# A change to a kernel

A Trainium2 kernel in raw Bass. Each change is traced through the code before it is run; then its result is given, and at the end why.

## The inputs

From the reference program:

~~~python
D_MODEL = 1024
BATCH = 1
SEQ = 512
DEPTH = 2
F_WIDTH = D_MODEL
F_GROUP_DIM = 128
F_GROUPS = F_WIDTH // F_GROUP_DIM
RET_HEADS = 4
RET_DK = D_MODEL // RET_HEADS
RET_DV = D_MODEL // RET_HEADS
RET_QK = RET_HEADS * RET_DK
RET_V = RET_HEADS * RET_DV
CHUNK = 128
ROPE_BASE = 10000.0
DECAY_OFFSET_FWD = 0.0
DECAY_OFFSET_BWD = 0.5
D_FF = 2816
CONV_WIDTH = 3
N_MOD = 6
EPS = 1e-6
IN_SIZES = (F_WIDTH, RET_QK, RET_QK, RET_V, RET_V, D_MODEL, D_MODEL)
D_IN = F_WIDTH + 2 * RET_QK + 2 * RET_V + 2 * D_MODEL
DEPTH_2 = 1
CTX_LEN = 256
GRID_W = 64
N_MOD_2 = 9
M_HEADS = 4
M_HD = 128
M_W = M_HEADS * M_HD
CONV_W = 3
POOL_WINDOWS = (2, 4, 8, 16)
POOL_GROUPS = len(POOL_WINDOWS)
POOL_W = 512
POOL_GW = POOL_W // POOL_GROUPS
MIX_W = M_W + POOL_W
M_COLS = 3 * M_W + 4 * M_HEADS
IN_COLS = M_COLS + POOL_W
_drawn_inputs = setup_inputs
def setup_inputs(seed=0):
    out = dict(first_inputs(seed))
    for name, value in second_inputs(seed + 1).items():
        if name != "x":
            out[name + "_2"] = value
    return out
def setup_inputs(seed=0):
    import zlib
    import numpy as np
    out = dict(_drawn_inputs(seed))
    spreads = {}
    factors = {'norm1_g': 6.387,
     'norm2_g': 5.009,
     'conv_b': 5.343,
     'conv_b_2': 3.691,
     'i_bias_2': 8.0,
     'head_norm_2': 4.978}
    for name, (base, spread) in spreads.items():
        noise = np.random.default_rng([zlib.crc32(name.encode()), seed]).standard_normal(out[name].shape)
        drawn = base * np.exp(spread * noise) if base else spread * noise
        out[name] = __import__('jax').numpy.asarray(drawn.astype(out[name].dtype))
    for name, factor in factors.items():
        out[name] = (out[name] * factor).astype(out[name].dtype)
    return out
~~~

## The kernel

This version passes the check below. Parts that the changes do not touch are left out, as marked.

~~~python
from contextlib import ExitStack
import numpy as np
import concourse.bass as bass
from concourse import mybir
F32 = mybir.dt.float32
F32R = mybir.dt.float32r
ALU = mybir.AluOpType
ACT = mybir.ActivationFunctionType
S = 512
C = 256
D = 1024
DT = 8
FF = 2816
NH = 4
EPS = 1e-6
GATE_ROWS = 36
NS = 4
NW = 3
AHEAD = 2
NSLOT = 18
# ... lines 21 to 34 left out
        self.chunks = []
        self.values = {}
        self.places = {}
        self.upto = {}
class Signal:
    def __init__(self, name, sem, plan, step=1):
        self.name, self.sem, self.step, self.n = name, sem, step, 0
# ... lines 42 to 44 left out
    def up(self, *names):
        self.n += self.step
        for name in names:
            self.value[name] = self.n
        return self.step
    def at(self, name):
        return 1 if self.dry else self.value[name]
class Lane:
# ... lines 53 to 55 left out
    def wait_ge(self, signal, *name):
        value = signal.at(name)
        if self.passed.get(signal.name, 0) < value:
            self.passed[signal.name] = value
            self.e.wait_ge(signal.sem, value)
class Ring:
# ... lines 62 to 66 left out
    def wait(self, lane, i):
        if self.freed[i] is not None:
            signal, was = self.freed[i]
            lane.wait_ge(signal, *was)
    def hand(self, i, signal, *freed):
        self.freed[i] = (signal, freed)
    def take(self, lane, name, signal, *freed):
        i = self.n % self.size
        self.n += 1
        self.wait(lane, i)
        before = self.freed[i]
        self.freed[i] = (signal, freed)
        self.place[name] = i, before and (before[0].name, before[1])
        return i
# ... lines 81 to 85 left out
    def of(self, *name):
        return self.place[name][0] if name in self.place else 0
    def before(self, *name):
        return self.place[name][1] if name in self.place else None
class Walk:
    def __init__(self, load=None, work=None):
        self.load, self.work = load, work
        self.n, self.d, self.done = 16, 0, {("ada", 0, 0), ("ada", 0, 1)}
# ... lines 94 to 115 left out
        for _ in range(2 if self.d == 0 else 1):
# ... lines 117 to 120 left out
    def tick(self):
        if self.whole and self.n < len(MODS) and self.vectors(self.n) == 1:
            self.step()
        else:
            self.half_step()
        self.ticks += 1
        some, of = self.pace
        if self.ticks * some // of > (self.ticks - 1) * some // of:
            self.advance()
# ... lines 130 to 135 left out
def program(nc, ws, wm, xT, cT, params, cond, consts, sel_d, out, plan):
    dry, chunks, upto = plan.dry, plan.chunks, plan.upto
    signals = {}
    ctx = ExitStack()
    with ctx:
        def signal(name, step=1):
            signals[name] = Signal(name, ctx.enter_context(nc.semaphore(f"s_{name}")), plan, step)
            return signals[name]
        def sb(name, shape, dt=F32, stack=None):
            return (stack or ctx).enter_context(nc.sbuf_tensor(name, shape, dt))
# ... lines 146 to 152 stand in the diff
        par_in, cond_in, idn_in, dft_in, c_in, rope_in, sel_in, mask_in, stored = (
            signal(n, 16) for n in ("par", "cond", "idn", "dft", "c", "rope", "sel", "mask", "out"))
        stage = sb("stage", [128, NS, 1024])
        WH = sb("WH", [128, NW, 1024], F32R)
        WL = sb("WL", [128, NW, 1024], F32R)
        HH = sb("HH", [128, DT, S], F32R)
        HL = sb("HL", [128, DT, S], F32R)
        GH = sb("GH", [128, NSLOT, S], F32R)
        GL = sb("GL", [128, NSLOT, S], F32R)
        GHf = GH[:, :, :].rearrange("p a b -> p (a b)")
        GLf = GL[:, :, :].rearrange("p a b -> p (a b)")
        X = sb("X", [128, DT, S])
        Z = sb("Z", [128, DT, S])
# ... lines 166 to 187 left out
        CH = sb("CH", [128, 256], F32R, stack=st1)
        CL = sb("CL", [128, 256], F32R, stack=st1)
# ... lines 190 to 204 left out
        sd = Ring("sd", 3, plan)
        sw = Ring("sw", 5, plan)
        sn = Ring("sn", 2, plan)
        def SA(*name):
            return SCR[:, sa.of(*name), :]
        def SD(*name):
            return SCR[:, 4 + sd.of(*name), :]
# ... lines 212 to 215 left out
        def bank(*name):
            return PS[banks.of(*name)]
        def par(name, i, n=1):
            return PAR[:, PCOLS[name] + i:PCOLS[name] + i + n]
        def slot(i, n=S):
# ... lines 221 to 234 left out
        def mod_buffer(m):
            b = m % 6 if m < 16 else m % 2
            return b, MST[:, b, :] if b < 2 else Z[:, 2 * (b - 2):2 * (b - 1), :].rearrange("p a b -> p (a b)")
# ... lines 238 to 244 left out
        def keys(h, c):
            a = h * 768 + c * 128
            return (UH[:, a:a + 128], UL[:, a:a + 128]) if c < 2 else \
                (GH[:, 13, (c - 2) * 128:(c - 1) * 128], GL[:, 13, (c - 2) * 128:(c - 1) * 128])
        def maximum(h, d):
# ... lines 250 to 258 stand in the diff
        for w in range(3):
            SCORES["qk", 0, w] = n
            n += 1
        SCORES["sc", 0, 0] = n
        n += 1
# ... lines 264 to 282 left out
        def tensor(e):
            pe = Lane(e)
            cur = {"n": -1, "used": 8}
            def block(*specs):
                if cur["used"] + len(specs) > 8:
                    cur["n"] += 1
                    cur["used"] = 0
                    if dry:
                        chunks.append([])
                    pe.wait_ge(wlo, "w", cur["n"])
                if dry:
                    chunks[cur["n"]].extend(specs)
                a = cur["used"] * 128
                cur["used"] += len(specs)
                b = cur["used"] * 128
# ... lines 298 to 307 stand in the diff
                    upto[name] = cur["n"]
            def done(inst, *names):
                inst.then_inc(mm.sem, mm.up(*names))
                for name in names:
                    upto[name] = cur["n"]
            def take_bank(name, freed_by, *freed):
                return PS[banks.take(pe, name, freed_by, *freed)]
            def lin(name, nk, spec, mov, o, ready=None, bg=True):
                for k in range(nk):
                    if ready:
                        pe.wait_ge(lo, *ready(k))
                    wh, wl = block(spec(k))
                    inst = mm3(o, wh, wl, *mov(k), k == 0, k == nk - 1)
                    if k == nk - 1:
                        ended(inst, name)
                    elif cur["used"] == 8:
                        ended(inst)
                if bg:
                    walk.tick()
            def lin2(names, specs, mov, outs, norm):
                close()
                for k in range(8):
                    mh, ml = mov(k)
                    blocks = [block(*[spec(k) for spec in specs])]
                    pairs = [(blocks[0][0][:, a:a + 128], blocks[0][1][:, a:a + 128]) for a in (0, 128)]
                    pe.wait_ge(hi, "h", norm, k)
# ... lines 334 to 344 left out
            def several(names, spec, mov, tiles, norm):
                close()
                for k in range(8):
                    mh, ml = mov(k)
                    parts = []
                    for i in range(len(names)):
                        wh, wl = block(spec(i, k))
                        parts.append((wh, wl, cur["n"], cur["used"] == 8))
                    upto[(norm, k)] = cur["n"]
                    pe.wait_ge(hi, "h", norm, k)
# ... lines 355 to 399 left out
            def rms_last(k, n, freed_by, *freed):
                pe.wait_ge(power, k)
# ... lines 402 to 404 left out
                done(inst, ("bc", k))
                stat["free"] = (freed_by, freed)
            def token_mix(l):
# ... lines 408 to 414 left out
                warm(4)
                def channel_dft(g):
                    p = take_bank(("cd", l, g), lo, "cd", l, g)
                    pe.wait_ge(dv, "zero", l)
                    pe.wait_ge(lo, "dft")
# ... lines 420 to 431 stand in the diff
                    lin((what, l, n), 8, lambda k: ("w_in", l, k * 128, (base + n) * 128), hx, p[:, :])
                early = EARLY[l]
                tiles = [take_bank(("u", l, g), ev, "u", l, g) for g in range(early)]
                several([("u", l, g) for g in range(early)], lambda g, k: ("w_in", l, k * 128, g * 128), hx, tiles, ("n1", l))
                for j in range(8):
                    g = early + j
                    if g < 8:
                        p = take_bank(("u", l, g), ev, "u", l, g)
                        lin(("u", l, g), 8, lambda k: ("w_in", l, k * 128, g * 128), hx, p[:, :])
                    else:
# ... lines 442 to 467 stand in the diff
                            p = take_bank(("qk", l, h, w, t), dv, "ropeB", l, h, w, 1)
                            lin(("qk", l, h, w, t), 8, lambda k: ("w_in", l, k * 128, (base + t) * 128), hx, p[:, :])
                def part_b(h, first=None, second=None):
                    close()
                    v = [take_bank(("v", l, h, t), lo, "v", l, h, t) for t in range(4)]
                    for k in range(8):
                        wh, wl = block(*[("w_in", l, k * 128, (24 + 2 * h + c) * 128) for c in range(2)])
                        for t in range(4):
                            mh, ml = HH[:, k, t * 128:t * 128 + 128], HL[:, k, t * 128:t * 128 + 128]
                            inst = mm3(v[t][:, 0:256], mh, ml, wh, wl, k == 0, k == 7)
                        if k == 7:
                            ended(inst, ("v", l, h))
                        elif cur["used"] == 8:
                            ended(inst)
# ... lines 482 to 498 left out
                def part_d(h):
                    pe.wait_ge(lo, "v", l, h, 3)
                    for t in range(2):
                        p = take_bank(("y", l, h, t), dv, "y", l, h, t)
                        for jt in range(4):
                            a = (jt % 2) * 256 + t * 128
                            pe.wait_ge(plo, "s", l, h, jt)
# ... lines 506 to 548 left out
                def up(c):
                    p = take_bank(("up", l, c), dv, "up", l, c)
                    lin(("up", l, c), 8, lambda k: ("ffn_up", l, k * 128, c * 128), hx, p[:, :])
# ... lines 552 to 660 left out
            for k in range(8):
                wh, wl = block(*[("w_in2", 0, k * 128, 512 + q * 128) for q in range(4)])
                upto["v2x", k] = cur["n"]
                for c in range(2, 6):
                    at = slice((c - 2) * 128, (c - 1) * 128)
# ... lines 666 to 676 left out
            for k in range(8):
                wh, wl = block(("gate", 0, k * 128, 0))
# ... lines 679 to 681 left out
            for h in range(NH):
                px = take_bank(("ux", h), dv, "ux", h)
                pc = take_bank(("uc", h), dv, "uc", h)
                for k in range(8):
                    wh, wl = block(("w_in2", 0, k * 128, h * 128))
# ... lines 687 to 694 left out
            for k in range(8):
                wh, wl = block(*[("w_in2", 0, k * 128, 512 + q * 128) for q in range(4)])
# ... lines 697 to 703 left out
            def columns_of_gates():
# ... lines 705 to 707 left out
                for c in range(10):
                    src = T3[:, c * 128:c * 128 + 128] if c < 6 else T1[:, (c - 4) * 128:(c - 3) * 128]
# ... lines 710 to 718 left out
            for k in range(8):
                wh, wl = block(*[("w_in2", 0, k * 128, 1552 + q * 128) for q in range(4)])
# ... lines 721 to 753 left out
            def sums(h, c):
# ... lines 755 to 765 left out
                for d in range(2):
# ... lines 767 to 770 left out
                    pe.wait_ge(plo, "e", h, c, d)
                    mm3(PS[2 * (h % 2) + d][:, a:b], *va, eh, el, c == 0, c == 5)
                    e.matmul(DEN[0:2, a:b], ROW[:, d, :], eh, start=c == 0 and d == 0, stop=False, skip_group_check=True)
                    inst = e.matmul(DEN[0:2, a:b], ROW[:, d, :], el, start=False, stop=c == 5 and d == 1,
                                    skip_group_check=True)
# ... lines 776 to 796 left out
            def pool_mean(g):
# ... lines 798 to 800 left out
                for t in range(4):
                    ph, pl = block(*[("poolm", g, t * 128, q * 128) for q in range(4)])
# ... lines 803 to 808 left out
            def pool_out(g):
                p = PS[banks.put(pe, 2 + g % 2, ("po", g), lo, "po", g)]
                pe.wait_ge(lo, "pm", g)
                wh, wl = block(("pool_w", g, 0, 0))
# ... lines 813 to 828 left out
            for h in range(NH):
                more = h + 1 < NH
# ... lines 831 to 854 left out
            def early_tile(nn):
# ... lines 856 to 860 left out
                for k in (0, 1, 2, 4, 5, 6, 7):
                    pe.wait_ge(lo, *(("po", k - 4) if k > 3 else ("mix", k)))
                    wh, wl = block(("w_out2", 0, k * 128, nn * 128))
# ... lines 864 to 874 left out
            for nn in range(4):
                pe.wait_ge(lo, "mix", 3)
                wh, wl = block(("w_out2", 0, 3 * 128, nn * 128))
# ... lines 878 to 886 left out
            for _ in ada_out(1, 0, S, 4):
                pass
            warm(40)
            for _ in ada_norm(2, 0, S, 4):
# ... lines 891 to 893 left out
            for _ in ada_out(2, 0, S, 4):
                pass
        def scalar(e):
            act = Lane(e)
            at = {"w": 0}
            def weights(name=None, ahead=AHEAD):
                want = -1 if name is None else upto.get(name, -1)
# ... lines 901 to 910 stand in the diff
                act.wait_ge(*mod_freed(mod_before(m)))
                e.dma_start(w, wm[m]).then_inc(modl[b].sem, modl[b].up(("m", m)))
            def mod_work(m, d):
                which, l, v, d = MODS[m]
                if which == "cond":
# ... lines 916 to 920 left out
            def high(dst, src, *name, **more):
                e.activation(dst, src, ACT.Identity if "bias" in more else ACT.Copy, **more).then_inc(hi.sem, hi.up(name))
            def take(name, freed_by, *freed):
                return SCR[:, sa.take(act, name, freed_by, *freed), :]
            def square(k, t, src, n, first=False):
                if first:
                    if k in FIRST_SQUARE:
                        act.wait_ge(mm, "ss", FIRST_SQUARE[k])
                    e.activation(SSQ[:, 0:n], src, ACT.Square).then_inc(sq.sem, sq.up(("sq", k, t)))
                else:
                    T = take(("sq", k, t), *((mm, "ss", k) if k in IN_TURN and t == (1 if k[0] == "r" else 7) else added_by(k, t)))
                    e.activation(T[:, 0:n], src, ACT.Square).then_inc(sq.sem, sq.up(("sq", k, t)))
# ... lines 933 to 938 left out
            def token_mix(l):
# ... lines 940 to 942 left out
                if l == 0:
                    weights(ahead=AHEAD)
# ... lines 945 to 947 left out
                for t in range(DT):
                    affine_one(k, t, S, hx, lambda t: MOD[:, l, t:t + 1])
                    weights((k, t), ahead=1)
                if l == 0:
                    mod_load(16)
                    act.wait_ge(dft_in, "dft")
                    high(CH[:, :], DFTF, "dft")
# ... lines 955 to 961 stand in the diff
                def copy_u(g):
                    U = take(("U", l, g), dv, "fold", l, g)
                    act.wait_ge(mm, "u", l, g)
                    e.activation(U, bank("u", l, g)[:, :], ACT.Copy).then_inc(ev.sem, ev.up(("u", l, g)))
                def fold_high(g):
                    uh = folded(g)[0]
                    W = SD("fold", l, g)
                    act.wait_ge(dv, "fold", l, g)
                    if g > 1:
                        act.wait_ge(mm, "cd", l, g - 2)
# ... lines 972 to 974 left out
                    high(uh[:, 0:256], W[:, 0:256], "uf0", l, g)
                    high(uh[:, 257:512], W[:, 257:512], "uf1", l, g)
                    high(uh[:, 512:513], W[:, 256:257], "uf2", l, g)
                def gate(what, n):
# ... lines 979 to 984 left out
                    e.activation(T, bank(what, l, n)[:, :], ACT.Sigmoid).then_inc(ev.sem, ev.up((what, l, n)))
# ... lines 986 to 991 left out
                for j in range(8):
                    g = early + j
                    if g < 8:
                        weights(("u", l, g))
                        walk.tick()
                        copy_u(g)
                    else:
                        gate("gf", g - 8)
# ... lines 1000 to 1014 stand in the diff
                            weights(("qk", l, h, w, t))
                            walk.tick()
                        for half in range(2):
                            act.wait_ge(dv, "rot", l, h, w, half)
                            act.wait_ge(mm, *(("s", l, h - 1, 3) if h else ("yf", l, 7)))
                            high(GH[:, 2 * w + half, :], SD("ropeA", l, h, w, half), "qk", l, h, w, half)
                def part_b(h, first=None, second=None):
# ... lines 1022 to 1025 left out
                    for q in range(2):
                        J = take(("junk", l, h, q), ev, "vs", l, h, 2 * q + 1)
# ... lines 1028 to 1034 left out
                        act.wait_ge(mm, *(("y", l, h - 1, 1) if h else ("yf", l, 7)))
# ... lines 1036 to 1039 left out
                    for t in range(2):
# ... lines 1041 to 1044 left out
                        e.activation(T, bank("g", l, h, t)[:, :], ACT.Silu).then_inc(ev.sem, ev.up(("g", l, h, t)))
                def part_c(h):
                    for jt in range(4):
                        act.wait_ge(dv, "s", l, h, jt)
                        act.wait_ge(mm, *(("y", l, h - 1, 1) if h else ("yf", l, 7)))
# ... lines 1050 to 1057 left out
                def part_e(h):
                    for t in range(2):
                        act.wait_ge(dv, "yn", l, h, t)
                        act.wait_ge(mm, "yf", l, 7)
# ... lines 1062 to 1088 left out
            def conv_ffn(l):
# ... lines 1090 to 1092 left out
                act.wait_ge(mm, "yr", l, 7)
# ... lines 1094 to 1169 left out
            def swiglu(who, f, half, n, zt):
                for jj in range(11):
# ... lines 1172 to 1176 left out
                    e.activation(T, bank("sa", who, half, jj)[:, 0:n], ACT.Silu).then_inc(ev.sem, ev.up(("sa", who, half, jj)))
# ... lines 1178 to 1183 left out
                for nn in range(8):
                    weights(("sd", who, half, nn))
                    walk.tick()
                    act.wait_ge(mm, "sd", who, half, nn)
                    if half == 0:
                        if who == "c" and nn == 0:
                            act.wait_ge(modv, "m", len(MODS) - 1)
                        e.activation(zt(nn), bank("sd", who, 0, nn)[:, 0:n], ACT.Copy).then_inc(ev.sem, ev.up(("sd", who, 0, nn)))
                    else:
                        act.wait_ge(dv, "sd", who, 1, nn)
# ... lines 1194 to 1225 left out
            def output_gate(h):
                act.wait_ge(mm, "og", h)
                e.activation(Z[:, h, :], bank("og", h)[:, :], ACT.Sigmoid).then_inc(ev.sem, ev.up(("og", h)))
# ... lines 1229 to 1271 left out
            def running_max(h, d):
                act.wait_ge(mm, "mx", h, d)
                act.wait_ge(padd, "out+", ("ao", 0, 0), 6)
                e.activation(maximum(h, d), STAT[:, :], ACT.Copy).then_inc(ev.sem, ev.up(("mx", h, d)))
# ... lines 1276 to 1290 left out
            def exponents(h, c):
                for d in range(2):
# ... lines 1293 to 1295 left out
                    src = maximum(h, d)[:, a:b]
# ... lines 1297 to 1300 left out
                    before = sw.before("e", h, c, d)
                    if before:
                        act.wait_ge(signals[before[0]], *before[1])
# ... lines 1304 to 1326 left out
            def normalize(h, d):
                act.wait_ge(mm, "nb", h, d)
                T = SCR[:, 5 + sn.take(act, ("dn", h, d), *((lo, "mix", h) if d == 0 else (dv, "hh", h))), :]
                e.activation(T, STAT[:, :], ACT.Copy).then_inc(ev.sem, ev.up(("nb", h, d)))
# ... lines 1331 to 1368 left out
            for h in range(NH):
                more = h + 1 < NH
# ... lines 1371 to 1394 left out
            for nn in range(8):
# ... lines 1396 to 1400 left out
                e.activation(Z[:, nn, :], PS[WOB[nn]][:, :], ACT.Copy).then_inc(ev.sem, ev.up(("wo", nn)))
                act.wait_ge(ev, "wo", nn)
                square(("ao", 1, 0), nn, Z[:, nn, :], S, first=nn == 0)
            for _ in ada_out(1, 0, S, xx, (2, 0)):
                pass
            act.wait_ge(mm, "wo", 7)
            for _ in ada_norm(2, 0, S, hx):
# ... lines 1408 to 1410 left out
            for _ in ada_out(2, 0, S, xx, None):
                pass
        def vector(e):
            dve = Lane(e)
            at = {"w": 0}
            def weights(name=None, ahead=AHEAD):
                want = -1 if name is None else upto.get(name, -1)
# ... lines 1418 to 1425 stand in the diff
                if which == "cond":
                    return
                b, w = mod_buffer(m)
                if which == "ada":
                    dve.wait_ge(ev, "silu")
# ... lines 1431 to 1442 left out
                for i, (a, b, products) in enumerate(parts):
                    if i:
                        dve.wait_ge(modv, "m", m, d, 0)
                    e.tensor_tensor_reduce(out=products, in0=a, in1=b, scale=1.0, scalar=res if i else bias, op0=ALU.mult,
                                           op1=ALU.add, accum_out=res).then_inc(
                                               modv.sem, modv.up(("m", m), ("m", m, d, i), (which, l, v)))
            walk = Walk(work=mod_work)
            def made(inst, *name):
                inst.then_inc(dv.sem, dv.up(name))
            def take(name, freed_by, *freed):
                return SCR[:, 4 + sd.take(dve, name, freed_by, *freed), :]
            def low(dst, src, high_part, *name):
                dve.wait_ge(hi, *name)
                e.tensor_tensor(dst, src, high_part.bitcast(F32), ALU.subtract).then_inc(lo.sem, lo.up(name))
            def low_of(dst, src, high_part, scalar, op, *name):
                dve.wait_ge(hi, *name)
                e.scalar_tensor_tensor(out=dst, in0=src, scalar=scalar, in1=high_part.bitcast(F32), op0=op,
                                       op1=ALU.subtract).then_inc(lo.sem, lo.up(name))
            def add_square(k, t, n):
# ... lines 1462 to 1465 left out
                e.tensor_tensor(SSQ[:, 0:n], SSQ[:, 0:n], SA("sq", k, t)[:, 0:n], ALU.add).then_inc(
                    ssq.sem, ssq.up(("sum", k, t)))
            def rms_first(k, n):
                nt = n // 128
                dve.wait_ge(mm, "ss", k)
                if NORMS.index(k):
                    dve.wait_ge(power, NORMS[NORMS.index(k) - 1])
# ... lines 1473 to 1497 left out
            def token_mix(l):
# ... lines 1499 to 1511 left out
                else:
# ... lines 1513 to 1520 left out
                    for t in range(DT):
# ... lines 1522 to 1525 left out
                        made(e.scalar_tensor_tensor(out=AB[:, t:t + 1], in0=MOD[:, 0, 8 + t:9 + t], scalar=1.0,
                                                    in1=par("n1", t), op0=ALU.add, op1=ALU.mult), "ab", k, t)
# ... lines 1528 to 1530 left out
                        weights((k, t), ahead=1)
                        next(steps)
                if l == 0:
                    low(CL[:, :], DFTF, CH[:, :], "dft")
                else:
# ... lines 1536 to 1547 stand in the diff
                def fold(g):
                    U = SA("U", l, g)
                    W = take(("fold", l, g), lo, "uf", l, g)
                    dve.wait_ge(ev, "u", l, g)
                    e.tensor_tensor(W[:, 1:256], U[:, 1:256], U[:, 511:256:-1], ALU.add)
                    e.tensor_tensor(W[:, 257:512], U[:, 1:256], U[:, 511:256:-1], ALU.subtract)
                    made(e.tensor_copy(W[:, 0:512:256], U[:, 0:512:256]), "fold", l, g)
                def fold_low(g):
                    uh, ul = folded(g)
                    W = SD("fold", l, g)
                    dve.wait_ge(dv, "zero", l)
                    low(ul[:, 0:256], W[:, 0:256], uh[:, 0:256], "uf0", l, g)
                    low(ul[:, 257:512], W[:, 257:512], uh[:, 257:512], "uf1", l, g)
                    dve.wait_ge(hi, "uf2", l, g)
                    e.tensor_tensor(ul[:, 512:513], W[:, 256:257], uh[:, 512:513].bitcast(F32), ALU.subtract).then_inc(
                        lo.sem, lo.up(("uf", l, g)))
                def gate(what, n):
                    weights((what, l, n))
                    walk.tick()
# ... lines 1567 to 1570 left out
                for j in range(8):
                    g = early + j
                    if g < 8:
                        weights(("u", l, g))
                        walk.tick()
                    else:
                        gate("gf", g - 8)
                    if j + 2 < 8:
                        fold(j + 2)
# ... lines 1580 to 1596 stand in the diff
                            weights(("qk", l, h, w, t))
                            walk.tick()
                        p0, p1 = (bank("qk", l, h, w, t) for t in range(2))
                        dve.wait_ge(rope_in, "rope")
                        for half in range(2):
                            A = take(("ropeA", l, h, w, half), lo, "qk", l, h, w, half)
                            B = take(("ropeB", l, h, w, half), dv, "rot", l, h, w, half)
                            ca, cb = (0, 1) if half == 0 else (1, 0)
                            dve.wait_ge(mm, "qk", l, h, w, 1)
                            made(e.tensor_tensor(A, p0[:, :], ROPE[ca], ALU.mult), "ropeA", l, h, w, half)
                            made(e.tensor_tensor(B, p1[:, :], ROPE[cb], ALU.mult), "ropeB", l, h, w, half)
                            dve.wait_ge(dv, "ropeB", l, h, w, half)
                            made(e.tensor_tensor(A, A, B, ALU.subtract if half == 0 else ALU.add), "rot", l, h, w, half)
                            low(GL[:, 2 * w + half, :], A, GH[:, 2 * w + half, :], "qk", l, h, w, half)
# ... lines 1611 to 1664 left out
                for n in range(8):
# ... lines 1666 to 1670 left out
                    dve.wait_ge(mm, "yr", l, n)
                    dve.wait_ge(ev, "gr", l, n)
                    made(e.tensor_tensor(T, bank("yr", l, n)[:, :], T, ALU.mult), "yr", l, n)
                    dve.wait_ge(dv, "yr", l, n)
# ... lines 1675 to 1686 left out
            def conv_ffn(l):
# ... lines 1688 to 1699 left out
                for half in range(2):
                    for jj in range(11):
# ... lines 1702 to 1716 left out
                        A, B = SA("up", l, j0), SA("up", l, 22 + j0)
# ... lines 1718 to 1796 left out
            def swiglu(who, f, half, n, zt):
# ... lines 1798 to 1809 left out
                for nn in range(8):
                    weights(("sd", who, half, nn))
                    walk.tick()
                    if half:
                        z = zt(nn)
                        dve.wait_ge(mm, "sd", who, 1, nn)
                        dve.wait_ge(ev, "sd", who, 0, nn)
                        made(e.tensor_tensor(z, bank("sd", who, 1, nn)[:, 0:n], z, ALU.add), "sd", who, 1, nn)
# ... lines 1818 to 1973 left out
            def normalize(h, d):
# ... lines 1975 to 1978 left out
                if d:
                    A = SN("dn", h, 0)
                    dve.wait_ge(dv, "nrm", h, 1)
                    made(e.tensor_tensor(A, A, T, ALU.add), "hh", h)
            def head_norm(h):
                A = SN("dn", h, 0)
# ... lines 1985 to 2010 left out
            for h in range(NH):
                more = h + 1 < NH
# ... lines 2013 to 2051 left out
        def gpsimd(e):
            pool = Lane(e)
            def root(k, n):
# ... lines 2055 to 2059 left out
                e.tensor_tensor(V4[:, 4:4 + nt], V4[:, 0:nt], HM[:, 0:nt], ALU.pow).then_inc(power.sem, power.up((k,)))
            def add_square(k, t):
# ... lines 2062 to 2065 left out
                e.tensor_tensor(SSQ[:, :], SSQ[:, :], SA("sq", k, t), ALU.add).then_inc(pssq.sem, pssq.up(("sum", k, t)))
            def out(j, col, n, xt):
                k = ("ao", j, col)
                root(k, n)
                for t in range(0, DT, 2):
                    T = SD("out", k, t)[:, 0:n]
                    pool.wait_ge(dv, "out", k, t)
                    e.tensor_tensor(xt(t), xt(t), T, ALU.add).then_inc(padd.sem, padd.up(("out+", k, t)))
            def low(dst, src, high_part, *name):
                pool.wait_ge(hi, *name)
                e.tensor_tensor(dst, src, high_part.bitcast(F32), ALU.subtract).then_inc(plo.sem, plo.up(name))
# ... lines 2077 to 2084 stand in the diff
                    if h + 1 < NH:
                        scores_low(l, h + 1)
                root(("n2", l), S)
            root(("an", 0, 1), C)
            root(("fin",), S)
            for t in range(1, DT, 2):
# ... lines 2091 to 2110 left out
        def sync(e):
# ... lines 2112 to 2118 left out
            def load(i):
                if i >= NS:
                    sp.wait_ge(wlo, "w", i - NS)
                e.dma_start(stage[:, i % NS, :], ws[i]).then_inc(landed[i % NS].sem, landed[i % NS].up(("w", i)))
# ... lines 2123 to 2134 left out
            e.dma_start(DFTF, consts[:, 128:384]).then_inc(dft_in.sem, dft_in.up(("dft",)))
# ... lines 2136 to 2173 left out
        block = ctx.enter_context(nc.Block())
# ... lines 2175 to 2179 left out
def constants():
# ... lines 2181 to 2185 left out
    c[:, 256:384] = np.sin(ang) / 256
    inv = np.float32(10000.0) ** (-np.arange(128, dtype=np.float32) / np.float32(128))
    ang = (np.arange(512, dtype=np.float32)[None, :] * inv.astype(np.float32)[:, None]).astype(np.float64)
    c[:, 384:896] = np.cos(ang)
    c[:, 896:1408] = np.sin(ang)
    d = np.arange(896)[None, :] - 384 - np.arange(128)[:, None]
    for h in range(4):
        gf = 1 - 2.0 ** -(5.0 + h)
        gb = 1 - 2.0 ** -(5.5 + h)
        c[:, 1408 + h * 896:1408 + (h + 1) * 896] = np.where(d >= 0, gf ** np.abs(d), gb ** np.abs(d)) / 16
    c[:, 4992:5120] = np.where(i[:, None] <= i[None, :], 0, 1e4)
    c[:, 5120:5248] = np.where(i[:, None] >= i[None, :], 0, 1e4)
    sel = np.zeros((GATE_ROWS, 8, 128), np.float32)
    for d2 in range(2):
        for h in range(4):
# ... lines 2201 to 2210 stand in the diff
            m = np.zeros((n, n))
            lo, hi = win // 2, win - 1 - win // 2
            for t in range(n):
                a, b = max(t - lo, 0), min(t + hi, n - 1)
                m[t, a:b + 1] = 1.0 / (b - a + 1)
            return m
        poolm[g] = (np.kron(mean(8), mean(64)) - np.eye(512)).T
    return c, sel.reshape(GATE_ROWS, 1024), dft.astype(np.float32), poolm.astype(np.float32)
def kernel(x, c, norm1_g, norm2_g, ada_w, ada_b, w_in, w_fourier, w_ret, w_out, ffn_up, conv_w, conv_b,
# ... lines 2220 to 2224 left out
    A = lambda a: np.ascontiguousarray(a)
    consts, sel, dft, poolm = constants()
# ... lines 2227 to 2231 left out
    def put(name, a, at=0):
        a = A(a)
        P[:, PCOLS[name] + at:PCOLS[name] + at + a.shape[1]] = a
    cols = lambda a: A(a).reshape(-1, 128).T
# ... lines 2236 to 2239 left out
    put("bmod", np.repeat(cols(b_mod_2), 2, axis=1))
# ... lines 2241 to 2243 left out
    put("cb", cols(conv_b))
    put("cw2", cols(conv_w_2))
    put("cb2", cols(conv_b_2))
    put("hn", cols(head_norm_2))
    put("ps", cols(pool_scale_2))
# ... lines 2249 to 2255 stand in the diff
    def build(plan):
        nc = bacc.Bacc("TRN2", target_bir_lowering=False, num_devices=1, dynamic_dma_scratch_size=1024)
        n = len(plan.chunks) or 1024
        ins = {"ws": (n, 128, 1024), "wm": (len(MODS), 128, 1024), "cond": (128, 1024), "xT": (8, 128, S), "cT": (8, 128, C), "params": (128, NP),
               "consts": consts.shape, "sel": sel.shape}
# ... lines 2261 to 2268 left out
    chunks = plan.chunks
# ... lines 2270 to 2286 left out
~~~

## The check

Each version is built for the chip and then run in the instruction-level simulator with its race detector on. The run must end, and the outputs must be finite and agree with the reference within bounds. A version can fail by a data race, a semaphore race, a deadlock, NaN or inf, wrong values, a read of memory that it has not written, or a refusal by the build. The simulator fills memory that was never written with NaN and refuses most reads of bytes that still belong to an earlier tile.

## Change 1, to the kernel above

~~~diff
--- before.py
+++ after.py
@@ -146,7 +146,7 @@
         mm = signal("mm")
         whi, hi, ev, sq = (signal(n) for n in ("whi", "hi", "ev", "sq"))
         wlo, lo, dv, ssq, modv = (signal(n) for n in ("wlo", "lo", "dv", "ssq", "modv"))
-        plo, pssq, power, padd = (signal(n) for n in ("plo", "pssq", "pow", "padd"))
+        plo, pssq, power, padd, pw = (signal(n) for n in ("plo", "pssq", "pow", "padd", "pw"))
         landed = [signal(f"ws{i}", 16) for i in range(NS)]
         modl = [signal(f"md{i}", 16) for i in range(6)]
         x_in = [signal(f"x{t}", 16) for t in range(DT)]
@@ -250,9 +250,24 @@
             return Z[:, 4 + 2 * (h % 2) + d, :]
         def folded(g):
             a = 16 * S if g % 2 == 0 else 0
-            return GHf[:, a:a + 640], GLf[:, a:a + 640]
+            return GHf[:, a:a + 514], GLf[:, a:a + 514]
+        def spectrum(T, g):
+            a = (g % 2) * 64
+            return T[:, 8 + g // 2, :].rearrange("p (t c) -> p t c", c=128)[:, :, a:a + 64]
+        def spectra(q, t):
+            return GH[:, 8 + q, t * 128:t * 128 + 128], GL[:, 8 + q, t * 128:t * 128 + 128]
+        def middle(T, g):
+            return T[:, 12, 0:32].rearrange("p (t g) -> p t g", g=8)[:, :, g]
+        def transform(p, a, b):
+            return p[:, 0:264].rearrange("p (t c) -> p t c", c=66)[:, :, a:b]
+        MIDDLE = GHf[:, 13 * S:15 * S], GLf[:, 13 * S:15 * S]
         def low_stage(i):
+            if chunks[i][0][0] == "w_middle":
+                return stage[:, i % NS, :], *MIDDLE
             return stage[:, i % NS, :], WH[:, i % NW, :], WL[:, i % NW, :]
+        def folded_weights(i):
+            name, l, _, q = chunks[i][0]
+            return (l, q // 128) if name == "w_rows" else None
         WOB = [0, 1, 4, 5, 2, 3, 0, 1]
         SCORES = {}
         n = 0
@@ -298,10 +313,10 @@
                 return WH[:, cur["n"] % NW, a:b], WL[:, cur["n"] % NW, a:b]
             def close():
                 cur["used"] = 8
-            def mm3(o, wh, wl, mh, ml, start, stop):
-                e.matmul(o, wh, mh, start=start, stop=False)
-                e.matmul(o, wh, ml, start=False, stop=False)
-                return e.matmul(o, wl, mh, start=False, stop=stop)
+            def mm3(o, wh, wl, mh, ml, start, stop, **more):
+                e.matmul(o, wh, mh, start=start, stop=False, **more)
+                e.matmul(o, wh, ml, start=False, stop=False, **more)
+                return e.matmul(o, wl, mh, start=False, stop=stop, **more)
             def ended(inst, *names):
                 inst.then_inc(mm.sem, mm.up(*names, ("w", cur["n"])))
                 for name in names:
@@ -420,12 +435,11 @@
                     pe.wait_ge(lo, "uf", l, g)
                     uh, ul = folded(g)
                     for t in range(4):
-                        cc = slice(0, 128) if t < 2 else slice(128, 256)
-                        o = p[:, t * 128:t * 128 + 128]
-                        inst = mm3(o, uh[:, t * 128:t * 128 + 128], ul[:, t * 128:t * 128 + 128], CH[:, cc], CL[:, cc],
-                                   True, t != 2)
-                        if t == 2:
-                            mm3(o, uh[:, 512:640], ul[:, 512:640], CH[:, 0:128], CL[:, 0:128], False, True)
+                        cc = slice(0, 66) if t < 2 else slice(128, 194)
+                        mm3(p[:, t * 66:t * 66 + 66], uh[:, t * 128:t * 128 + 128], ul[:, t * 128:t * 128 + 128],
+                            CH[:, cc], CL[:, cc], t == 0, False, skip_group_check=True)
+                    inst = mm3(p[0:2, 132:198], uh[:, 512:514], ul[:, 512:514], CH[:, 0:66], CL[:, 0:66], False, True,
+                               skip_group_check=True)
                     done(inst, ("cd", l, g))
                 def gate(what, base, n):
                     p = take_bank((what, l, n), ev, what, l, n)
@@ -442,26 +456,47 @@
                         gate("gf", 40, g - 8)
                     channel_dft(j)
                 close()
-                tabs = []
-                held = []
-                for q in range(2):
-                    tabs.append(block(*[("dft", 0, 2 * q * 128, c * 128) for c in range(4)]))
-                    tabs.append(block(*[("dft", 0, (2 * q + 1) * 128, c * 128) for c in range(4)]))
-                    held.append(("w", cur["n"]))
-                for g in range(8):
-                    p = take_bank(("f", l, g), lo, "f", l, g)
-                    pe.wait_ge(lo, "cd", l, g)
-                    for t in range(4):
-                        inst = mm3(p[:, :], GH[:, 8 + g, t * 128:t * 128 + 128], GL[:, 8 + g, t * 128:t * 128 + 128],
-                                   *tabs[t], t == 0, t == 3)
-                    done(inst, ("f", l, g), *(held if g == 7 else []))
+                block(*[("w_middle", l, 0, c * 128) for c in range(8)])
+                held = [("w", cur["n"])]
+                t01 = block(*[("dft", 0, 0, c * 128) for c in range(7)])
+                close()
+                t2 = block(*[("dft", 0, 128, c * 128) for c in range(4)])
+                tabs = [("w", cur["n"] - 1), ("w", cur["n"])]
+                for q in range(4):
+                    p = take_bank(("f", l, q), lo, "f", l, q)
+                    pe.wait_ge(lo, "cd", l, 2 * q + 1)
+                    st = [spectra(q, t) for t in range(4)]
+                    mm3(p[:, :], *st[2], *t2, True, False, skip_group_check=True)
+                    for t in range(2):
+                        mm3(p[:, 0:258], *st[t], *(x[:, t * 258:t * 258 + 258] for x in t01), False, False, skip_group_check=True)
+                    inst = mm3(p[:, 256:512], *st[3], *(x[:, 516:772] for x in t01), False, True, skip_group_check=True)
+                    done(inst, ("f", l, q), *held)
+                    held = []
+                p = take_bank(("f64", l), lo, "f64", l)
+                for t in range(3):
+                    tab = t2 if t == 2 else t01
+                    at = 0 if t == 2 else t * 258
+                    inst = mm3(p[0:8, 0:258], GH[:, 12, t * 8:t * 8 + 8], GL[:, 12, t * 8:t * 8 + 8], *(x[:, at:at + 258] for x in tab), t == 0, t == 2)
+                done(inst, ("f64", l), *tabs)
                 close()
                 for n in range(8):
                     if n >= early:
                         gate("gf", 40, n)
-                    p = take_bank(("yf", l, n), dv, "yf", l, n)
-                    lin(("yf", l, n), 8, lambda k: ("w_fourier", l, k * 128, n * 128), slot, p[:, :],
-                        lambda k: ("f", l, k))
+                    pa = take_bank(("ya", l, n), dv, "ysum", l, n)
+                    pb = take_bank(("yb", l, n), ev, "yb", l, n)
+                    wh, wl = block(*[("w_rows", l, q * 128, n * 128) for q in range(4)],
+                                   *[("w_mirror", l, q * 128, n * 128) for q in range(4)])
+                    for q in range(4):
+                        pe.wait_ge(lo, "f", l, q)
+                        w = slice(q * 128, q * 128 + 128)
+                        mm3(pa[:, 0:258], wh[:, w], wl[:, w], GH[:, q, 0:258], GL[:, q, 0:258], q == 0, False)
+                    pe.wait_ge(lo, "f64", l)
+                    w = slice(n * 128, n * 128 + 128)
+                    mm3(pa[:, 0:258], *(x[0:8, w] for x in MIDDLE), GH[0:8, 4, 0:258], GL[0:8, 4, 0:258], False, True)
+                    for q in range(4):
+                        w = slice(512 + q * 128, 640 + q * 128)
+                        inst = mm3(pb[:, 0:256], wh[:, w], wl[:, w], GH[:, q, 256:512], GL[:, q, 256:512], q == 0, q == 3)
+                    ended(inst, ("yf", l, n))
                 def part_a(h):
                     for w, base in ((0, 8 + 2 * h), (1, 16 + 2 * h)):
                         for t in range(2):
@@ -901,10 +936,18 @@
                 while at["w"] <= min(want + ahead, len(chunks) - 1):
                     i = at["w"]
                     src, wh, _ = low_stage(i)
-                    act.wait_ge(landed[i % NS], "w", i)
                     if i >= NW:
                         act.wait_ge(mm, "w", i - NW)
-                    e.activation(wh, src, ACT.Copy).then_inc(whi.sem, whi.up(("w", i)))
+                    of = folded_weights(i)
+                    if of:
+                        act.wait_ge(pw, "wsum", *of)
+                        e.activation(wh[:, 0:512], SD("wsum", *of), ACT.Copy)
+                        e.activation(wh[:, 512:1024], src[:, 512:1024], ACT.Copy).then_inc(whi.sem, whi.up(("w", i)))
+                    else:
+                        act.wait_ge(landed[i % NS], "w", i)
+                        if chunks[i][0][0] == "w_middle" and chunks[i][0][1]:
+                            act.wait_ge(mm, "yr", 0, 7)
+                        e.activation(wh, src, ACT.Copy).then_inc(whi.sem, whi.up(("w", i)))
                     at["w"] += 1
             def mod_load(m):
                 b, w = mod_buffer(m)
@@ -955,7 +998,8 @@
                 def dft_high(g):
                     weights(("cd", l, g))
                     act.wait_ge(mm, "cd", l, g)
-                    high(GH[:, 8 + g, :], bank("cd", l, g)[:, :], "cd", l, g)
+                    high(spectrum(GH, g), transform(bank("cd", l, g), 0, 64), "cd", l, g, 0)
+                    high(middle(GH, g), transform(bank("cd", l, g), 64, 65)[:, :, 0], "cd", l, g)
                 early = EARLY[l]
                 weights(("u", l, early - 1))
                 walk.tick()
@@ -1000,15 +1044,19 @@
                     dft_high(j)
                     if j + 2 < 8:
                         fold_high(j + 2)
-                for g in range(8):
-                    weights(("f", l, g), ahead=1)
-                    act.wait_ge(mm, "f", l, g)
-                    high(GH[:, g, :], bank("f", l, g)[:, :], "f", l, g)
+                for q in range(4):
+                    weights(("f", l, q), ahead=1)
+                    act.wait_ge(mm, "f", l, q)
+                    high(GH[:, q, :], bank("f", l, q)[:, :], "f", l, q)
+                act.wait_ge(mm, "f64", l)
+                high(GH[0:8, 4, 0:258], bank("f64", l)[0:8, 0:258], "f64", l)
                 for n in range(8):
                     if n >= early:
                         gate("gf", n)
                     weights(("yf", l, n))
-                    walk.tick()
+                    T = take(("yb", l, n), dv, "ysum", l, n)
+                    act.wait_ge(mm, "yf", l, n)
+                    e.activation(T[:, 1:256], bank("yb", l, n)[:, 1:256], ACT.Copy).then_inc(ev.sem, ev.up(("yb", l, n)))
                 def part_a(h):
                     for w in range(2):
                         for t in range(2):
@@ -1418,8 +1466,16 @@
                 while at["w"] <= min(want + ahead, len(chunks) - 1):
                     i = at["w"]
                     src, wh, wl = low_stage(i)
-                    dve.wait_ge(whi, "w", i)
-                    e.tensor_tensor(wl, src, wh.bitcast(F32), ALU.subtract).then_inc(wlo.sem, wlo.up(("w", i)))
+                    of = folded_weights(i)
+                    if of:
+                        T = take(("wsum", *of), wlo, "w", i)
+                        dve.wait_ge(whi, "w", i)
+                        e.tensor_tensor(wl[:, 0:512], T, wh[:, 0:512].bitcast(F32), ALU.subtract)
+                        e.tensor_tensor(wl[:, 512:1024], src[:, 512:1024], wh[:, 512:1024].bitcast(F32), ALU.subtract).then_inc(
+                            wlo.sem, wlo.up(("w", i)))
+                    else:
+                        dve.wait_ge(whi, "w", i)
+                        e.tensor_tensor(wl, src, wh.bitcast(F32), ALU.subtract).then_inc(wlo.sem, wlo.up(("w", i)))
                     at["w"] += 1
             def mod_work(m, d):
                 which, l, v, t = MODS[m]
@@ -1536,12 +1592,13 @@
                     dve.wait_ge(mm, "dn", l - 1, 1, 7)
                 for T in (GHf, GLf):
                     for a in (16 * S, 0):
-                        z = T[:, a:a + 640]
-                        e.memset(z[:, 512:640].bitcast(F32), 0.0).then_inc(dv.sem, dv.up(("zero0", l)))
+                        z = T[:, a:a + 514]
+                        e.memset(z[:, 513:514].bitcast(F32), 0.0).then_inc(dv.sem, dv.up(("zero0", l)))
                         made(e.memset(z[:, 256:257].bitcast(F32), 0.0), "zero", l)
                 def dft_low(g):
                     weights(("cd", l, g))
-                    low(GL[:, 8 + g, :], bank("cd", l, g)[:, :], GH[:, 8 + g, :], "cd", l, g)
+                    low(spectrum(GL, g), transform(bank("cd", l, g), 0, 64), spectrum(GH, g), "cd", l, g, 0)
+                    low(middle(GL, g), transform(bank("cd", l, g), 64, 65)[:, :, 0], middle(GH, g), "cd", l, g)
                 early = EARLY[l]
                 weights(("u", l, early - 1))
                 walk.tick()
@@ -1580,17 +1637,23 @@
                     dft_low(j)
                     if j + 2 < 8:
                         fold_low(j + 2)
-                for g in range(8):
-                    weights(("f", l, g), ahead=1)
-                    low(GL[:, g, :], bank("f", l, g)[:, :], GH[:, g, :], "f", l, g)
+                for q in range(4):
+                    weights(("f", l, q), ahead=1)
+                    low(GL[:, q, :], bank("f", l, q)[:, :], GH[:, q, :], "f", l, q)
+                low(GL[0:8, 4, 0:258], bank("f64", l)[0:8, 0:258], GH[0:8, 4, 0:258], "f64", l)
                 for n in range(8):
                     if n >= early:
                         gate("gf", n)
                     weights(("yf", l, n))
-                    walk.tick()
-                    dve.wait_ge(mm, "yf", l, n)
+                    A, B = bank("ya", l, n), SA("yb", l, n)
+                    T = take(("ysum", l, n), dv, "yf", l, n)
+                    dve.wait_ge(ev, "yb", l, n)
+                    e.tensor_tensor(T[:, 1:256], A[:, 1:256], B[:, 1:256], ALU.add)
+                    e.tensor_tensor(T[:, 257:512], A[:, 255:0:-1], B[:, 255:0:-1], ALU.subtract)
+                    made(e.tensor_copy(T[:, 0:512:256], A[:, 0:512:256]), "ysum", l, n)
                     dve.wait_ge(ev, "gf", l, n)
-                    made(e.tensor_tensor(Z[:, n, :], bank("yf", l, n)[:, :], Z[:, n, :], ALU.mult), "yf", l, n)
+                    dve.wait_ge(dv, "ysum", l, n)
+                    made(e.tensor_tensor(Z[:, n, :], T, Z[:, n, :], ALU.mult), "yf", l, n)
                 def part_a(h):
                     for w in range(2):
                         for t in range(2):
@@ -2077,8 +2140,19 @@
             def scores_low(l, h):
                 for jt in range(4):
                     low(GL[:, 6 + jt, :], SD("s", l, h, jt), GH[:, 6 + jt, :], "s", l, h, jt)
+            def weight_sums(l, n):
+                i = upto["yf", l, n]
+                w = stage[:, i % NS, :]
+                before = sd.before("wsum", l, n)
+                if before:
+                    pool.wait_ge(signals[before[0]], *before[1])
+                pool.wait_ge(landed[i % NS], "w", i)
+                e.tensor_tensor(SD("wsum", l, n), w[:, 0:512], w[:, 512:1024], ALU.add)
+                e.tensor_tensor(w[:, 512:1024], w[:, 0:512], w[:, 512:1024], ALU.subtract).then_inc(pw.sem, pw.up(("wsum", l, n)))
             for l in range(2):
                 root(("n1", l), S)
+                for n in range(8):
+                    weight_sums(l, n)
                 scores_low(l, 0)
                 for h in range(NH):
                     root(("r", l, h), S)
@@ -2201,10 +2275,14 @@
             sel[32 * d2 + h, d2 * 4 + h] = 1
     j = np.arange(512)
     ph = 2 * np.pi * ((j[:256, None] * j[None, :]) % 512) / 512
-    dft = np.zeros((512, 512))
-    dft[:256] = np.cos(ph)
-    dft[256:] = -np.sin(ph)
-    dft[256] = np.where(j % 2 == 0, 1, -1)
+    dft = np.zeros((256, 1024))
+    dft[:128, 0:256] = np.cos(ph[:128, :256])
+    dft[:128, 256] = np.cos(ph[:128, 256])
+    dft[:128, 258:514] = np.cos(ph[128:, :256])
+    dft[:128, 514] = np.cos(ph[128:, 256])
+    dft[:128, 517:772] = -np.sin(ph[128:, 1:256])
+    dft[128:, 257:512] = -np.sin(ph[:128, 1:256])
+    dft[128, 0:257] = np.where(j[:257] % 2 == 0, 1, -1)
     poolm = np.zeros((4, 512, 512))
     for g, win in enumerate((2, 4, 8, 16)):
         def mean(n):
@@ -2249,7 +2327,13 @@
     for d in range(2):
         P[32 * d:32 * d + 4, PCOLS["ib"]] = A(i_bias_2)[0, d]
         P[32 * d:32 * d + 4, PCOLS["fb"]] = A(f_bias_2)[0, d]
-    src = {"w_in": A(w_in), "w_fourier": A(w_fourier), "w_ret": A(w_ret), "w_out": A(w_out), "ffn_up": A(ffn_up),
+    wf = A(w_fourier).reshape(2, 8, 128, 1024)
+    mirror = np.zeros((2, 8, 64, 1024), np.float32)
+    mirror[:, :, 1:] = wf[:, :, :64:-1]
+    middle = np.zeros((2, 128, 1024), np.float32)
+    middle[:, :8] = wf[:, :, 64]
+    src = {"w_in": A(w_in), "w_rows": A(wf[:, :, :64]).reshape(2, 512, 1024), "w_mirror": mirror.reshape(2, 512, 1024),
+           "w_middle": middle, "w_ret": A(w_ret), "w_out": A(w_out), "ffn_up": A(ffn_up),
            "ffn_down": A(ffn_down), "ada_w": A(ada_w), "w_mod": A(w_mod_2), "ffn_w_in": A(ffn_w_in_2)[0],
            "ffn_w_out": A(ffn_w_out_2)[0], "w_in2": A(w_in_2), "w_out2": A(w_out_2), "w_q": A(w_q_2)[0],
            "w_k": A(w_k_2)[0], "pool_w": A(pool_w_2)[0], "gate": gate[None], "dft": dft[None], "poolm": poolm}
~~~

### Trace

1. The hunks, in order.
- A new semaphore `pw`.
- `folded` shrinks to 514 columns. New views: `spectrum` (slots 8-11), `middle` (slot 12, 32 columns), `transform` (66-column groups in a bank), `MIDDLE` (slots 13-14).
- `low_stage` sends "w_middle" chunks to `MIDDLE`; `folded_weights` recognises "w_rows" chunks.
- `mm3` passes keywords on.
- PE: `channel_dft` makes 4 groups of 66 columns plus a two-row product; the "f" stage has 4 tiles plus "f64"; "yf" uses banks "ya" and "yb".
- ACT: weight copies, two highs per "cd", four "f" plus "f64", and "yb" copies into the SA ring.
- DVE: weight lows, memsets, matching lows, and "ysum" in the sd ring.
- Pool: `weight_sums`. Host: new `dft`, `w_rows`, `w_mirror`, `w_middle`.

2. Does the arithmetic hold? With A the cos·cos part and B the −sin·sin part, channel 128−c carries A−B. So y[s] = ΣA(w_c+w_{128−c}) + ΣB(w_c−w_{128−c}), and y[512−s] changes the sign of B. `wf[:, :, :64:-1]` runs 127..65, which is 63 rows into `mirror[:, :, 1:]`, so c=1 pairs with 127 and c=0 with zero. Pool writes the sum to SD and rows minus mirror into `w[:, 512:1024]`. `pa` takes the first half with columns 0:258, `pb` the second with 256:512, where column 256+s is B(s) for s from 1 to 255. `T[:, 257:512]` takes A(255..1) minus B(255..1), and 512−257=255. Columns 0 and 256 come from `A[:, 0:512:256]`. The algebra closes.

3. Tables. `t01` is 7 blocks, 896 columns: 0:258, 258:516 and 516:772 are used. Columns 257, 515 and 516 are zero. `t2` covers rows 128..255, columns 0..511: row 128 holds the alternating sign for U[256], the rest −sin from column 257. Row 0 of the t=2 spectrum receives U[256] by the `p[0:2, 132:198]` product; its own odd part is the zeroed column 256. Column 513 is zeroed too, so partition 1 gains nothing. Channel 64 has sin(πj)=0, so three terms suffice for "f64"; its column 257 carries a stray term, and `pa` column 257 is never read. Values close.

4. PSUM bits. In `channel_dft`, start is true at t=0 only. The Trainium skill's PSUM page says a first matmul clears the bits of the whole bank in the quadrants written, and a later one overwrites where the bit is clear. Groups t=1..3 use disjoint columns 66:264, so each overwrites first and then adds. The two-row product lands on set bits and adds. In "f", `st[2]` writes all 512 columns with start and the others add. `pa` and `pb` are separate banks, each opened at q=0. No loss.

5. Is every read byte written? `transform` reads columns 0:264, all written. Slot 12 columns 0:32 are complete at g=7; PE at q=3 waits for lo "cd" of 7 before "f64". `MIDDLE[0:8]` is filled from a full chunk, and `block` waits wlo. `T` "yb" is written at 1:256 and read at 1:256. Nothing is unwritten.

6. Chunk order. Let m be the middle chunk, m+1 `t01`, m+2 `t2`, m+3 yf 0 (when early>0). `held` signals m at f 0; `tabs` signals m+1 and m+2 at "f64". ACT at `weights(("f", l, 0), ahead=1)` reaches m+3 and waits mm for m, which f 0 gives; f 0 needs only t01, t2, lo "cd" 1 and a bank. Could that cycle? DVE has already done the "cd" lows and m+2 needs mm of m−1, an earlier chunk. No cycle there.

7. The sd ring of 3. Takes run w0, w1, w2, y0, w3, y1, w4, y2, w5. Slots, counted from w0's: 0,1,2,0,1,2,0,1,2. w0 waits for lo "uf" of fold 5; y0 waits wlo of w0's chunk; w4 at n=2 waits dv "yf" 0, finished in DVE's trip 0. That trip needs ev "yb" 0, which ACT issues in its own trip 0. Pool waits `before` explicitly. The last, w7 at n=5 without gates, waits yf 3. With gates the look-ahead shortens. Closed.

8. Stage reuse. Pool waits `landed`, sums, then overwrites half in place; ACT waits pw, DVE waits whi, sync waits wlo before reload. The second Pool op overwrites what the first reads, on the same partitions, with no wait between them. The next increment of the landed semaphore is behind wlo, hence behind Pool's wait.

9. Slots 13-14 for l=1: ACT waits mm "yr",0,7. The later writer `part_e` waits mm "yf",l,7 in its printed line. The FFN in between is not fully printed; ACT reaches this chunk after the next norm. Closed as far as shown.

10. Two highs on one "cd" bank. ACT's first high raises hi ("cd",l,g,0), then its second reads columns 64, 130, 196, 262 of the same bank. DVE's first low waits only for the first hi and reads columns 0:64 of each group in that bank. Is this unordered? Yes: nothing holds DVE until the second high. Both are reads, of disjoint words, so no data is at risk between them in a byte-level sense. The skill's PSUM page does say reads against reads from two engines collide on silicon. Whether the detector reports two reads is not shown; a conflict on the bank is possible here. Pairings elsewhere: `ya` is DVE only, `yb` ACT only, f banks one high then one low.

11. Ticks. The yf loop loses `walk.tick()` on ACT and DVE, and `lin`, with its tick, leaves PE, so the three stay in step. 16 fewer ticks over two layers; whether the walk still finishes before `modv` of the last vector is needed rests on left-out lines.

12. Legality: Pool touches only SBUF; PE output widths 66, 258, 256 and 512 stay within a bank; widths are even; K=8 starts at partition 0. Each spec has four fields, so `folded_weights` unpacks.

13. Forecast: values, rings and chunk order close. The riskiest new access is DVE's first "cd" low beside ACT's second high in one bank; they are two reads of disjoint columns, with no writer until lo "cd" frees the bank. A pass is expected, with a bank conflict as the main alternative.

Verdict before the run: it passes the check (chance of passing: 60 in 100).

### Result

The version failed with a data race.

~~~text
PsumBankConflict: PSUM bank conflict (core 0): DVE READ(ps1) and the earlier Activation READ(ps1) both use PSUM bank 1, partitions 0-31, and nothing orders them: the earlier instruction is Activation instruction #49 and engine DVE is only synchronized with Activation instructions through #48.
Prior Instruction I-17383 : ACT Activation out=[dt.float32r@GH_set+6144:[[9216, 128], [8, 4]]] in=[dt.float32@ps1_set+64:[[512, 128], [66, 4]], 0, 1, 0] func=ActivationFunctionType.Copy  update:S[s_hi]++1
Current Instruction I-21553 : DVE TensorTensor wait:S[s_hi]>=16 out=[dt.float32r@GL_set+4096:[[9216, 128], [128, 4], [1, 64]]] in=[dt.float32@ps1_set:[[512, 128], [66, 4], [1, 64]], dt.float32@GH_set+4096:[[9216, 128], [128, 4], [1, 64]]] op=AluOpType.subtract  update:S[s_lo]++1
~~~

## Trying a fix

Step 10 found this. ACT #49, `I-17383`, is the second high, reading `ps1_set+64`; DVE `I-21553` is the first low, whose `S[s_hi]>=16` orders it only through #48. The DVE must wait for hi ("cd", l, g) before either low reads the bank.

~~~diff
--- before.py
+++ after.py
@@ -1598,4 +1598,5 @@
                 def dft_low(g):
                     weights(("cd", l, g))
+                    dve.wait_ge(hi, "cd", l, g)
                     low(spectrum(GL, g), transform(bank("cd", l, g), 0, 64), spectrum(GH, g), "cd", l, g, 0)
                     low(middle(GL, g), transform(bank("cd", l, g), 64, 65)[:, :, 0], middle(GH, g), "cd", l, g)
~~~

The added wait puts both ACT reads of every "cd" bank before both DVE reads. ACT issues its two highs back to back with no wait between them, so no cycle arises, and no count or space changes. The "f", "f64", "ya" and "yb" banks have no such pair. What remains is later code this early failure hid: the sd ring shared with Pool, slots 13 and 14 in layer 1, and the dropped ticks. A pass is somewhat more likely than not. Chance of passing: 64 in 100.

The patched version passed the check.

The run confirms that the added wait cures the race and that nothing it had hidden fails the check; the patched version was not run on a chip. It gives up only the overlap of DVE's first `low` with ACT's second `high`, which is the conflict itself. The change keeps its views, tables and both splits. The sd ring, slots 13 and 14 and the dropped ticks passed as they stood; for the slots in layer 1 and for the ticks the reason rests partly on left-out lines.

## Why change 1 failed

The rule that decides is the one on the Trainium skill's PSUM page: two engines must not access one bank and quadrant at once, reads included. Before the change each "cd" bank had one `high` and one `low`, ordered by that `high`'s own increment. A chip is exposed too: the page reports `PSUM_COLLISION` and wrong data for overlapping ScalarE and VectorE reads. Whether these two overlap in time on a chip was not tried.

The trace in hindsight. Step 10 found the exact pair, then discounted it: "no data is at risk between them in a byte-level sense". That does not carry over to PSUM. The page the step itself cites counts by bank and quadrant, not by address, and says colliding readers mostly get wrong data even at disjoint columns. Its further doubt, "Whether the detector reports two reads is not shown", was fair as to the text of the check; the message shows that it does.

Step 13 repeated the error: it named the access the riskiest, yet expected a pass because the two are "two reads of disjoint columns". Step 10 had rightly said that nothing holds DVE until the second `high`, so the conflict should have been the forecast and not the alternative.

The printed code was enough to see the missing order: `low` waits `hi` for exactly its own name, and that name belongs to the first of two activations on one bank. The patched version differs by one wait.

To carry over. When a change splits one engine's PSUM access into several, every access of another engine to the same bank and quadrant has to be ordered against each of them. Here a wait for the last read, before the other engine's first, does that. Disjoint columns, and both sides being reads, do not excuse a missing order.
